# A change to a kernel

A Trainium2 kernel in Tile for eight cores. Each change is traced through the code before it is run; then its result is given, and at the end why.

## The reference

~~~python
import jax, jax.numpy as jnp
from jax import lax
import numpy as np
D_MODEL = 1024
BATCH = 1
SEQ = 256
DEPTH = 2
CHUNK = 64
Q_BLOCK = 128
EPS = 1e-6
N_HEADS = 6
NOPE_DIM = 128
ROPE_DIM = 64
V_DIM = 128
Q_LORA = 384
KV_LORA = 256
ROPE_THETA = 10000.0
ATTN_WIDTH = N_HEADS * V_DIM
POOL_WINDOWS = (2, 4, 8, 16)
N_POOL_GROUPS = len(POOL_WINDOWS)
POOL_GROUP_DIM = 64
POOL_WIDTH = N_POOL_GROUPS * POOL_GROUP_DIM
MIX_WIDTH = ATTN_WIDTH + POOL_WIDTH
IN_COLS = Q_LORA + KV_LORA + ROPE_DIM + POOL_WIDTH
D_FF = 2816
N_EXPERTS = 8
TOP_K = 2
D_FF_EXPERT = 3584
N_DENSE = (DEPTH + 1) // 2
N_MOE = DEPTH // 2
kernel_name = "hybrid_mla_pool_moe_sandwich"
def rms_norm(x, g):
    xf = x.astype(jnp.float32)
    y = xf * lax.rsqrt(jnp.mean(xf * xf, axis=-1, keepdims=True) + EPS)
    return (y * g.astype(jnp.float32)).astype(x.dtype)
def rope_tables(seq):
    inv = 1.0 / (ROPE_THETA ** (jnp.arange(0, ROPE_DIM, 2, dtype=jnp.float32) / ROPE_DIM))
    ang = jnp.arange(seq, dtype=jnp.float32)[:, None] * inv[None, :]
    return jnp.cos(ang), jnp.sin(ang)
def apply_rope(x, cos, sin):
    x1, x2 = jnp.split(x.astype(jnp.float32), 2, axis=-1)
    return jnp.concatenate([x1 * cos - x2 * sin, x2 * cos + x1 * sin], axis=-1).astype(x.dtype)
def chunk_causal_mla(q_nope, q_rope, k_nope, k_rope, v):
    seq = q_nope.shape[1]
    scale = (NOPE_DIM + ROPE_DIM) ** -0.5
    outs = []
    for blk in range(seq // Q_BLOCK):
        q0, q1 = blk * Q_BLOCK, (blk + 1) * Q_BLOCK
        s = (jnp.einsum('bqhd,bkhd->bhqk', q_nope[:, q0:q1], k_nope[:, :q1])
             + jnp.einsum('bqhr,bkr->bhqk', q_rope[:, q0:q1], k_rope[:, :q1])).astype(jnp.float32) * scale
        q_chunk = jnp.arange(q0, q1) // CHUNK
        k_chunk = jnp.arange(q1) // CHUNK
        mask = k_chunk[None, :] <= q_chunk[:, None]
        s = jnp.where(mask[None, None], s, -jnp.inf)
        p = jax.nn.softmax(s, axis=-1).astype(v.dtype)
        outs.append(jnp.einsum('bhqk,bkhd->bqhd', p, v[:, :q1]))
    return jnp.concatenate(outs, axis=1)
def multiscale_pool(u, w, scale):
    b, seq, _ = u.shape
    ug = u.reshape(b, seq, N_POOL_GROUPS, POOL_GROUP_DIM)
    cs = jnp.cumsum(ug.astype(jnp.float32), axis=1)
    cs = jnp.pad(cs, ((0, 0), (1, 0), (0, 0), (0, 0)))
    t = jnp.arange(seq)
    pooled = []
    for g, win in enumerate(POOL_WINDOWS):
        start = jnp.maximum(t + 1 - win, 0)
        sums = cs[:, 1:, g] - jnp.take(cs[:, :, g], start, axis=1)
        cnt = (t + 1 - start).astype(jnp.float32)
        pooled.append(sums / cnt[None, :, None])
    pooled = jnp.stack(pooled, axis=2).astype(u.dtype) - ug
    y = jnp.einsum('bsgc,gcd->bsgd', pooled, w)
    return y.reshape(b, seq, POOL_WIDTH) * scale
def swiglu(h, w_gate, w_up, w_down):
    return (jax.nn.silu(h @ w_gate) * (h @ w_up)) @ w_down
def moe_swiglu(h, w_router, w_gate, w_up, w_down):
    logits = jnp.einsum('bsd,de->bse', h, w_router).astype(jnp.float32)
    top_val, top_idx = lax.top_k(logits, TOP_K)
    gates = jax.nn.softmax(top_val, axis=-1)
    combine = jnp.sum(jax.nn.one_hot(top_idx, N_EXPERTS, dtype=jnp.float32) * gates[..., None],
                      axis=-2).astype(h.dtype)
    out = jnp.zeros_like(h)
    for e in range(N_EXPERTS):
        out = out + combine[..., e:e + 1] * swiglu(h, w_gate[e], w_up[e], w_down[e])
    return out
def setup_float32(seed: int = 0) -> dict:
    key = jax.random.key(0)
    ks = iter(jax.random.split(key, 32))
    f32 = jnp.float32
    def w(shape, fan_in):
        return jax.random.normal(next(ks), shape, f32) * (fan_in ** -0.5)
    def gain(shape):
        return 1.0 + 0.05 * jax.random.normal(next(ks), shape, f32)
    return {
        "x": jax.random.normal(next(ks), (BATCH, SEQ, D_MODEL), f32),
        "attn_pre_g": gain((DEPTH, D_MODEL)),
        "attn_post_g": gain((DEPTH, D_MODEL)),
        "ffn_pre_g": gain((DEPTH, D_MODEL)),
        "ffn_post_g": gain((DEPTH, D_MODEL)),
        "w_in": w((DEPTH, D_MODEL, IN_COLS), D_MODEL),
        "q_norm_g": gain((DEPTH, Q_LORA)),
        "kv_norm_g": gain((DEPTH, KV_LORA)),
        "w_uq": w((DEPTH, Q_LORA, N_HEADS, NOPE_DIM + ROPE_DIM), Q_LORA),
        "w_ukv": w((DEPTH, KV_LORA, N_HEADS, NOPE_DIM + V_DIM), KV_LORA),
        "pool_w": w((DEPTH, N_POOL_GROUPS, POOL_GROUP_DIM, POOL_GROUP_DIM), POOL_GROUP_DIM),
        "pool_scale": gain((DEPTH, POOL_WIDTH)),
        "w_out": w((DEPTH, MIX_WIDTH, D_MODEL), MIX_WIDTH),
        "w_gate_d": w((N_DENSE, D_MODEL, D_FF), D_MODEL),
        "w_up_d": w((N_DENSE, D_MODEL, D_FF), D_MODEL),
        "w_down_d": w((N_DENSE, D_FF, D_MODEL), D_FF),
        "w_router": w((N_MOE, D_MODEL, N_EXPERTS), D_MODEL),
        "w_gate_e": w((N_MOE, N_EXPERTS, D_MODEL, D_FF_EXPERT), D_MODEL),
        "w_up_e": w((N_MOE, N_EXPERTS, D_MODEL, D_FF_EXPERT), D_MODEL),
        "w_down_e": w((N_MOE, N_EXPERTS, D_FF_EXPERT, D_MODEL), D_FF_EXPERT),
    }
def reference_float32(x, attn_pre_g, attn_post_g, ffn_pre_g, ffn_post_g, w_in, q_norm_g, kv_norm_g,
              w_uq, w_ukv, pool_w, pool_scale, w_out, w_gate_d, w_up_d, w_down_d,
              w_router, w_gate_e, w_up_e, w_down_e):
    b, seq, _ = x.shape
    cos, sin = rope_tables(seq)
    splits = [Q_LORA, Q_LORA + KV_LORA, Q_LORA + KV_LORA + ROPE_DIM]
    for l in range(DEPTH):
        h = rms_norm(x, attn_pre_g[l])
        z = h @ w_in[l]
        c_q, c_kv, k_rope, u_pool = jnp.split(z, splits, axis=-1)
        q = jnp.einsum('bsc,chd->bshd', rms_norm(c_q, q_norm_g[l]), w_uq[l])
        q_nope, q_rope = q[..., :NOPE_DIM], q[..., NOPE_DIM:]
        kv = jnp.einsum('bsc,chd->bshd', rms_norm(c_kv, kv_norm_g[l]), w_ukv[l])
        k_nope, v = kv[..., :NOPE_DIM], kv[..., NOPE_DIM:]
        q_rope = apply_rope(q_rope, cos[:, None, :], sin[:, None, :])
        k_rope = apply_rope(k_rope, cos, sin)
        a = chunk_causal_mla(q_nope, q_rope, k_nope, k_rope, v).reshape(b, seq, ATTN_WIDTH)
        p = multiscale_pool(u_pool, pool_w[l], pool_scale[l])
        mix = jnp.concatenate([a, p], axis=-1) @ w_out[l]
        x = x + rms_norm(mix, attn_post_g[l])
        h = rms_norm(x, ffn_pre_g[l])
        if l % 2 == 0:
            i = l // 2
            f = swiglu(h, w_gate_d[i], w_up_d[i], w_down_d[i])
        else:
            i = l // 2
            f = moe_swiglu(h, w_router[i], w_gate_e[i], w_up_e[i], w_down_e[i])
        x = x + rms_norm(f, ffn_post_g[l])
    return x
_drawn_inputs = setup_float32
def setup_float32(seed=0):
    import zlib
    import numpy as np
    out = dict(_drawn_inputs(seed))
    spreads = {}
    factors = {}
    for name, (base, spread) in spreads.items():
        noise = np.random.default_rng([zlib.crc32(name.encode()), seed]).standard_normal(out[name].shape)
        drawn = base * np.exp(spread * noise) if base else spread * noise
        out[name] = __import__('jax').numpy.asarray(drawn.astype(out[name].dtype))
    for name, factor in factors.items():
        out[name] = (out[name] * factor).astype(out[name].dtype)
    return out
def setup_inputs():
    return {k: jnp.asarray(v).astype(jnp.bfloat16) for k, v in setup_float32(0).items()}
def reference(**inputs):
    out = reference_float32(**{k: v.astype(jnp.float32) for k, v in inputs.items()})
    return jax.tree.map(lambda v: v.astype(jnp.bfloat16), out)
~~~

## The kernel

This version passes the check below. Parts that the changes do not touch are left out, as marked.

~~~python
import contextlib
import numpy as np
import concourse.bass as bass
import concourse.tile as tile
from concourse import mybir
BF = mybir.dt.bfloat16
F32 = mybir.dt.float32
F16 = mybir.dt.float16
U32 = mybir.dt.uint32
AF = mybir.ActivationFunctionType
OP = mybir.AluOpType
AX = mybir.AxisListType
# ... lines 13 to 19 stand in the diff
NEG = -1.0e30
def input_shard_spec():
    c8 = ("core_a", "core_b", "hbm")
    return {
        "x": (None, c8, None),
        "w_out": (None, c8, None),
        "w_gate_d": (None, None, c8),
        "w_up_d": (None, None, c8),
        "w_down_d": (None, c8, None),
        "w_gate_e": (None, c8, None, None),
        "w_up_e": (None, c8, None, None),
        "w_down_e": (None, c8, None, None),
    }
def _tables():
# ... lines 34 to 54 left out
    cf = np.zeros((128, 512), np.float32)
    cf[:, 0:128] = qm
    cf[0:64, 128:384] = cosf * SCALE
    cf[64:128, 128:384] = sinf * SCALE
    cf[:, 384:512] = np.arange(128)[None, :]
    pf = np.zeros((8, 128, 76), np.float32)
    pa = np.zeros((8, 128, 768), np.float32)
    t = np.arange(256)
    for c in range(8):
        for h in (0, 64):
            pf[c, h:h + 64, 0:32] = cosf[:, 32 * c:32 * c + 32]
            pf[c, h:h + 64, 32:64] = sinf[:, 32 * c:32 * c + 32]
        pf[c, :, 64] = 1.0 if c < 6 else 0.0
        pf[c, :, 65] = 1.0 if c == 6 else 0.0
        pf[c, :, 66] = 1.0 if c == 7 else 0.0
        pf[c, :, 67 + c] = 1.0
        if c >= 6:
            for half in range(2):
                win = (2, 4, 8, 16)[(c - 6) * 2 + half]
                start = np.maximum(t + 1 - win, 0)
# ... lines 75 to 86 left out
def _body(tc, ins, outs):
# ... lines 88 to 92 left out
    cf_d = nc.inline_tensor(cf_np, name="tab_cf")
    pf_d = nc.inline_tensor(pf_np, name="tab_pf")
    pa_d = nc.inline_tensor(pa_np, name="tab_pa")
    SYNC = mybir.DependencyInfo(mybir.DependencyClass.Sync, mybir.DependencyReason.DATA)
    def after(inst, ev):
        if ev is not None:
            tc.add_manual_dep(inst.ins, ev.ins.name, SYNC, reason="pace")
        return inst
    LNEXP, SILU = "natural_log_exp_and_others", "silu_and_others"
    st = contextlib.ExitStack()
    with st:
        P = st.enter_context(tc.sbuf_pool(name="pers", bufs=1))
# ... lines 105 to 107 left out
        def bank(dt=F32):
            return PS.tile([128, 512 if dt == F32 else 1024], dt, tag="bank", name="bank")
        def ring(pool=None):
            return (pool or GA).tile([128, 12288], BF, tag="ring", name="ring")
        ones = P.tile([128, 128], BF, name="ones")
        nc.vector.memset(ones[:], 1.0)
        epst = P.tile([128, 1], F32, name="epst")
# ... lines 115 to 119 left out
        def warm(n):
            if n > 0:
                sc = bank()
                for _ in range(n):
                    nc.tensor.matmul(sc[:, 0:256], ones[:], fill[:], start=True, stop=True)
        w_in_t = {}
        def load_w_in(l, ev=None):
# ... lines 127 to 132 left out
        def rope_columns(v, ev=None):
            for r in range(2):
                after(nc.gpsimd.tensor_copy(out=v[:, :, 960 + 64 * r:1024 + 64 * r], in_=v[:, :, 640:704]), ev)
                after(nc.gpsimd.tensor_copy(out=v[:, :, 1088 + 64 * r:1120 + 64 * r], in_=v[:, :, 672:704]), ev)
                after(nc.gpsimd.tensor_copy(out=v[:, :, 1120 + 64 * r:1152 + 64 * r], in_=v[:, :, 640:672]), ev)
        xb = P.tile([128, 256], BF, name="xb")
        cb = P.tile([128, 624], BF, name="cb")
        cf = P.tile([128, 512], F32, name="cf")
        qmat = cf[:, 0:128]
        ctab = cf[:, 128:384]
        iota = cf[:, 384:512]
        ident = cb[:, 0:128]
        gnames = ("attn_pre_g", "attn_post_g", "ffn_pre_g", "ffn_post_g")
        grow = P.tile([4, 8, 256], BF, name="grow")
# ... lines 147 to 149 left out
        wsrc = ins["w_in"][0].rearrange("(k p) c -> p k c", p=128)
        nc.sync.dma_start(out=w0[:, :, 384:704], in_=wsrc[:, :, 384:704])
        for q in range(4):
            (nc.scalar if q % 2 == 0 else nc.sync).dma_start(out=xb[q * 32:q * 32 + 32],
                                                             in_=ins["x"][0][:, q * 256:q * 256 + 256])
        nc.scalar.dma_start(out=cf[:, 0:128], in_=cf_d[:, 0:128])
        nc.sync.dma_start(out=cb[:], in_=cb_d[:, :])
        for i, nm in enumerate(gnames):
            nc.gpsimd.dma_start(out=grow[:, 2 * i:2 * i + 2],
                                                           in_=ins[nm].rearrange("l (q j) -> q l j", q=4))
# ... lines 160 to 162 left out
        pid = nc.sync.partition_id()
        head = nc.sync.snap(pid % 6)
        pf = P.tile([128, 76], F32, name="pf")
        nc.sync.dma_start(out=pf[:], in_=pf_d[bass.ds(pid, 1), :, :].rearrange("o p w -> p (o w)"))
        at = {}
        def load_qkv(l, ev=None):
            qg = P.tile([128, 5], BF, name=f"qg{l}")
            after(nc.sync.dma_start(out=qg[:, 0:3], in_=ins["q_norm_g"][l].rearrange("(k p) -> p k", p=128)), ev)
            after(nc.sync.dma_start(out=qg[:, 3:5], in_=ins["kv_norm_g"][l].rearrange("(k p) -> p k", p=128)), ev)
            qgf = P.tile([128, 5], F32, name=f"qgf{l}")
            wuq = P.tile([128, 3, 256], BF, tag="wuq", name=f"wuq{l}")
            after(nc.sync.dma_start(
                out=wuq[:, :, 0:192],
                in_=ins["w_uq"][l].rearrange("(k p) h d -> p k h d", p=128)[:, :, bass.ds(head, 1), :]
                .rearrange("p k o d -> p k (o d)")), ev)
            wkv = P.tile([128, 2, 256], BF, tag="wkv", name=f"wkv{l}")
            after(nc.sync.dma_start(
                out=wkv[:],
                in_=ins["w_ukv"][l].rearrange("(k p) h d -> p k h d", p=128)[:, :, bass.ds(head, 1), :]
                .rearrange("p k o d -> p k (o d)")), ev)
            at["qkv", l] = (wuq, wkv, qgf)
            at["qkv_raw", l] = qg
        def fold_gains(l):
            wuq, wkv, qgf = at["qkv", l]
            fuq = P.tile([128, 3, 256], F16, tag="fuq", name=f"fuq{l}")
            fkv = P.tile([128, 2, 256], F16, tag="fkv", name=f"fkv{l}")
            for k in range(3):
                nc.vector.tensor_scalar(out=fuq[:, k, 0:192], in0=wuq[:, k, 0:192], scalar1=qgf[:, k:k + 1],
                                        scalar2=None, op0=OP.mult)
            for k in range(2):
# ... lines 193 to 222 stand in the diff
            at["rest", l] = wo
# ... lines 224 to 232 stand in the diff
        wdd = dense[:, 5632:8704].rearrange("p (c d) -> p c d", c=3)
        groups = []
        def q_dense(ev):
            after(nc.sync.dma_start(out=wgd, in_=ins["w_gate_d"][0].rearrange("(k p) f -> p k f", p=128)), ev)
            after(nc.sync.dma_start(out=wud, in_=ins["w_up_d"][0].rearrange("(k p) f -> p k f", p=128)), ev)
            after(nc.sync.dma_start(out=wdd[:, 0:2], in_=ins["w_down_d"][0, 0:256].rearrange("(c p) d -> p c d", p=128)), ev)
            after(nc.sync.dma_start(out=wdd[0:96, 2], in_=ins["w_down_d"][0, 256:352]), ev)
        def moe_views(t):
            return (t[:, 0:4096].rearrange("p (k f) -> p k f", k=8),
                    t[:, 4096:8192].rearrange("p (k f) -> p k f", k=8),
                    t[:, 8192:12288].rearrange("p (c d) -> p c d", c=4))
        wgs = ins["w_gate_e"][0, 0].rearrange("(k p) f -> p k f", p=128)
        wus = ins["w_up_e"][0, 0].rearrange("(k p) f -> p k f", p=128)
        wds = ins["w_down_e"][0, 0].rearrange("(c p) d -> p c d", p=128)
        def moe_piece(g, piece, part, ev):
            if piece == 0 and part != 1:
                groups.append(moe_views(ring(GB if g < 4 or g == 6 else GA)))
            a, b, d = groups[g]
            lo, hi = {None: (0, 2), 0: (0, 1), 1: (1, 2)}[part]
            if piece < 8:
# ... lines 253 to 258 left out
                after(nc.sync.dma_start(out=w[:, k, c], in_=src[:, k, g * 512 + c.start:g * 512 + c.stop]), ev)
            else:
                c = slice(512 * lo, 512 * hi)
                after(nc.sync.dma_start(out=d[:, piece - 8, c], in_=wds[:, g * 4 + piece - 8, c]), ev)
        moe_list = [(g, p, None) for g in range(7) for p in range(12)]
        def moe_burst(n, ev):
            while n > 0 and moe_list:
                g, p, part = moe_list.pop(0)
                if part is None and n < 1:
                    moe_list.insert(0, (g, p, 1))
                    part = 0
                n -= 1 if part is None else 0.5
                moe_piece(g, p, part, ev)
        zsend = P.tile([128, 8, 32], F16, name="zsend")
        vp = P.tile([128, 2, 2, 128], F16, name="vp")
        nc.gpsimd.memset(vp[:], 0.0)
        gbt = P.tile([128, 8, 256], BF, name="gbt")
        def gain(i, eng):
            gps = bank()
# ... lines 278 to 282 left out
            else:
                nc.scalar.copy(out=o, in_=gps[:])
        gb = {(nm, l): gbt[:, 2 * i + l] for i, nm in enumerate(gnames) for l in range(2)}
        def coll(dst, src, **kw):
            with tc.collective(replica_groups=G8, shared_outs=[dst], sems=1) as cc:
                (r,) = cc.sems
                inc = cc.remote_dma_broadcast_einops(dst, src, remote_sem=r, **kw)
                cc.wait_inc(r, inc, acquire=[dst])
        def rsqrt_mean(o, tot):
            nc.scalar.activation(out=o, in_=tot, func=AF.Ln, scale=1.0 / 1024, bias=epst[:])
            nc.scalar.activation(out=o, in_=o, func=AF.Exp, scale=-0.5)
        def transposed(h):
            hT = P.tile([128, 2, 4, 32], F16, tag="hT", name="hT")
            pts = [bank(F16) for _ in range(2)]
            for jj in range(2):
                nc.tensor.transpose(pts[jj][:, 0:128], h[:, jj * 128:jj * 128 + 128], idh[:])
            warm(W["tr"])
            nc.scalar.copy(out=hT[:, 0].rearrange("p b c -> p (b c)"), in_=pts[0][:, 0:128])
            ev = nc.vector.tensor_copy(out=hT[:, 1].rearrange("p b c -> p (b c)"), in_=pts[1][:, 0:128])
            return hT, ev
        def jhalf(w, n):
            return w.rearrange("p (q n j) -> p n q j", n=2, q=4)[:, n]
        def summed(recv):
            out_banks = []
            for n in range(2):
                rv = recv[n][:].rearrange("p (b q j) -> p b q j", b=2, q=4)
                pt = bank()
# ... lines 310 to 313 left out
                out_banks.append(pt)
                if n == 0:
                    warm(W["sum"])
            return out_banks
        state = {}
        def residual(recv, gpost, gpre, mid=None):
            pt = summed(recv)
            stat = P.tile([128, 2, 3], F32, tag="stat", name="stat")
            junk = P.tile([128, 256], BF, tag="junk", name="junk")
            junk2 = P.tile([128, 256], F32, tag="junk2", name="junk2")
            u = P.tile([128, 256], F32, tag="u", name="u")
            sp = bank()
            for n in range(2):
                s_ = slice(n * 128, n * 128 + 128)
                nc.vector.tensor_tensor(out=u[:, s_], in0=pt[n][:, 0:128], in1=gpost[:, s_], op=OP.mult)
                nc.scalar.activation(out=junk[:, s_], in_=pt[n][:, 0:128], func=AF.Square, accum_out=stat[:, n, 0:1])
                nc.vector.scalar_tensor_tensor(out=junk2[:, s_], in0=u[:, s_], scalar=2.0, in1=x[:, s_],
                                               op0=OP.mult, op1=OP.mult, accum_out=stat[:, n, 1:2])
                nc.vector.scalar_tensor_tensor(out=junk2[:, s_], in0=u[:, s_], scalar=1.0, in1=u[:, s_],
                                               op0=OP.mult, op1=OP.mult, accum_out=stat[:, n, 2:3])
                warm(W[f"res{n}"])
                nc.tensor.matmul(sp[:, 0:3], qmat, stat[:, n], start=(n == 0), stop=(n == 1))
            if mid is None:
                warm(W["res2"])
            if mid is not None:
                mid[0](u)
                mid[1]()
            r1 = P.tile([128, 1], F32, tag="r1", name="r1")
            ss = P.tile([128, 2], F32, tag="ss", name="ss")
# ... lines 343 to 350 stand in the diff
            nc.vector.scalar_tensor_tensor(out=x[:], in0=u[:], scalar=r1[:], in1=x[:], op0=OP.mult, op1=OP.add)
            h = P.tile([128, 256], F16, tag="h", name="h")
            for n in range(2):
                s_ = slice(n * 128, n * 128 + 128)
                hi = nc.vector.scalar_tensor_tensor(out=h[:, s_], in0=x[:, s_], scalar=r2[:], in1=gpre[:, s_],
                                                    op0=OP.mult, op1=OP.mult)
# ... lines 357 to 369 stand in the diff
                incs = [cc.remote_dma_broadcast_einops(recv[n][:], part[:, n], remote_sem=cc.sems[n],
# ... lines 371 to 424 stand in the diff
            zt = P.tile([128, 4, 8, 32], F16, tag="zt", name="zt")
            zav = zall[:].rearrange("p r (c t) -> p c r t", c=8)
            for ch in range(4):
                nc.vector.tensor_copy(out=zt[:, ch], in_=zav[:, 3 + ch])
            def zb(ch, blk):
                return zt[:, ch - 3, blk * 4:blk * 4 + 4, :].rearrange("p a b -> p (a b)")
            qp = bank()
            for k in range(3):
                nc.tensor.matmul(qp[:, 0:256], fuq[:, k, 0:128], zc(k), start=(k == 0), stop=(k == 2))
            kp = bank()
            for k in range(2):
                nc.tensor.matmul(kp[:, 0:256], fkv[:, k, 0:128], zc(3 + k), start=(k == 0), stop=(k == 1))
            rp = bank()
            for k in range(3):
                nc.tensor.matmul(rp[:, 0:256], fuq[:, k, 128:256], zc(k), start=(k == 0), stop=(k == 2))
            qn = P.tile([128, 256], F16, tag="qn", name="qn")
            nc.scalar.activation(out=qn[:], in_=qp[:, 0:256], func=AF.Copy, scale=SCALE)
            kn = P.tile([128, 256], F16, tag="kn", name="kn")
            nc.scalar.copy(out=kn[:], in_=kp[:, 0:256])
            qr = P.tile([128, 256], F16, tag="qr", name="qr")
            nc.vector.tensor_tensor(out=qr[:], in0=rp[:, 0:256], in1=ctab, op=OP.mult)
            vpp = bank()
            for blk in range(2):
                for k in range(2):
                    nc.tensor.matmul(vpp[:, blk * 128:blk * 128 + 128], zb(3 + k, blk), fkv[:, k, 128:256],
                                     start=(k == 0), stop=(k == 1))
            upp = bank()
            for blk in range(2):
                for k in range(2):
                    nc.tensor.matmul(upp[:, blk * 128:blk * 128 + 128], zb(5 + k, blk), wp[:, k],
                                     start=(k == 0), stop=(k == 1))
            sp2 = {}
            for blk in (1, 0):
                n = 128 if blk == 0 else 256
                sp2[blk] = bank()
                dst = sp2[blk][:, 0:n]
                qs = slice(blk * 128, blk * 128 + 128)
                nc.tensor.matmul(dst, qn[:, qs], kn[:, 0:n], start=True, stop=False)
                nc.tensor.matmul(sp2[blk][:, n - 64:n], cb[0:1, 304:432], cb[0:1, 432:496], start=False, stop=False)
                nc.tensor.matmul(dst, qr[:, qs], zall[:, 0:n // 32, 224:256], start=False, stop=True)
            for h in range(2):
                nc.vector.tensor_copy(
# ... lines 467 to 489 stand in the diff
                    for h in range(2):
                        nc.tensor.matmul(ap[qb][:, 0:128], vp[:, sblk, h, :],
# ... lines 492 to 513 stand in the diff
            if idle is not None:
# ... lines 515 to 520 stand in the diff
        x = P.tile([128, 256], F32, name="x")
        nc.vector.tensor_copy(out=x[:], in_=xb[:])
        idh = P.tile([128, 128], F16, name="idh")
        nc.vector.tensor_copy(out=idh[:], in_=ident)
        warm(W["start"])
        p0 = bank()
        nc.tensor.matmul(p0[:, 0:1], qmat, ss0[:], start=True, stop=True)
        r0 = P.tile([128, 1], F32, tag="r2", name="r0")
        rsqrt_mean(r0[:], p0[:, 0:1])
        tot0 = P.tile([128, 1], F32, tag="tot", name="tot0", bufs=2)
        gain(0, 0)
        warm(W["g0"])
        h = P.tile([128, 256], F16, tag="h", name="h")
        nc.vector.scalar_tensor_tensor(out=h[:], in0=x[:], scalar=r0[:], in1=gb["attn_pre_g", 0], op0=OP.mult, op1=OP.mult)
        hT, _ = transposed(h)
# ... lines 536 to 541 stand in the diff
        def idle0():
            for i in range(1, 4):
                gain(i, 1)
        recv = attention(0, hT, (z0_event, lambda ev: moe_burst(B["a0"], ev)), idle0)
        h, _, _, _ = residual(recv, gb["attn_post_g", 0], gb["ffn_pre_g", 0])
        nc.scalar.preload_act_table_set(SILU)
        hT, ev = transposed(h)
        warm(W["h0"])
        hall = P.tile([128, 8, 256], F16, tag="all", name="hall")
        coll(hall[:], hT[:].rearrange("p a b c -> p (a b c)"), repeat="R p f -> S p R f")
        load_w_in(1, ev)
# ... lines 553 to 555 left out
        moe_burst(B["h0"], ev)
        gT = P.tile([128, 3, 2, 8, 16], BF, tag="gT", name="gT")
        for fc in range(3):
            m = 128 if fc < 2 else 96
            gu = bank()
            for w, o in ((wgd, 0), (wud, 256)):
                for k in range(8):
                    nc.tensor.matmul(gu[0:m, o:o + 256], w[:, k, fc * 128:fc * 128 + m],
                                     hall[:, :, (k % 2) * 128 + (k // 2) * 32:(k % 2) * 128 + (k // 2) * 32 + 32],
                                     start=(k == 0), stop=(k == 7))
            sg = P.tile([128, 512], F32, tag="sg", name="sg")
# ... lines 567 to 581 stand in the diff
        wr = P.tile([128, 8, 8], BF, name="wr")
        after(nc.sync.dma_start(out=wr[:], in_=ins["w_router"][0].rearrange("(k p) e -> p k e", p=128)), e)
        gpk = P.tile([128, 8], BF, name="gpk")
        after(nc.sync.dma_start(out=gpk[:], in_=ins["ffn_pre_g"][1].rearrange("(k p) -> p k", p=128)), e)
        h, _, _, _ = residual(recv, gb["ffn_post_g", 0], gb["attn_pre_g", 1])
        hT, _ = transposed(h)
        wrf = P.tile([128, 8, 8], F32, name="wrf")
        idf = P.tile([128, 128], F32, name="idf")
        lx = P.tile([32, 8], F32, name="lx")
        def logits(t, dst_bank):
            pt = bank()
# ... lines 593 to 597 left out
        def logits_mm(tT, bk):
            for k in range(8):
                nc.tensor.matmul(bk[0:32, 0:8], tT[:, k % 2, k // 2, :], wrf[:, k, :], start=(k == 0), stop=(k == 7))
        def z1_event(ev):
            moe_burst(B["z1"], ev)
            nc.gpsimd.tensor_copy(out=idf[:], in_=ident)
            nc.gpsimd.tensor_tensor(out=wrf[:], in0=wr[:], in1=gpk[:].unsqueeze(2).to_broadcast([128, 8, 8]), op=OP.mult)
        def idle1():
            tT = logits(x, None)
            lb = bank()
            logits_mm(tT, lb)
            nc.vector.tensor_copy(out=lx[:], in_=lb[0:32, 0:8])
        recv = attention(1, hT, (z1_event, lambda ev: moe_burst(B["a1"], ev)), idle1)
# ... lines 611 to 613 left out
        def mid1():
            hold["lb"] = bank()
            logits_mm(hold["tT"], hold["lb"])
        h, hev, r1, r2 = residual(recv, gb["attn_post_g", 1], gb["ffn_pre_g", 1], (mid0, mid1))
        hm = P.tile([128, 4, 2, 256], F16, tag="all", name="hm")
        lg = P.tile([32, 8], F32, name="lg")
        nc.vector.scalar_tensor_tensor(out=lg[:], in0=hold["lb"][0:32, 0:8], scalar=r1[0:32], in1=lx[:], op0=OP.mult, op1=OP.add)
# ... lines 621 to 623 left out
        nc.vector.tensor_tensor(out=gt[:, 0:1], in0=v8[:, 1:2], in1=v8[:, 0:1], op=OP.subtract)
        nc.scalar.activation(out=gt[:, 1:2], in_=gt[:, 0:1], func=AF.Exp, scale=r2[0:32])
# ... lines 626 to 634 left out
        nc.vector.tensor_scalar(out=gt[:, 2:3], in0=gt[:, 1:2], scalar1=1.0, scalar2=None, op0=OP.add)
        gev = nc.vector.tensor_scalar(out=m1[:], in0=iota[0:32, 0:8], scalar1=i8f[:, 1:2], scalar2=gt[:, 1:2], op0=OP.is_equal, op1=OP.mult)
        nc.vector.reciprocal(out=gt[:, 3:4], in_=gt[:, 2:3])
# ... lines 638 to 679 left out
        for half in range(2):
            bk = bank()
# ... lines 682 to 695 left out
        def overflow(ob):
# ... lines 697 to 708 left out
            with tc.For_i(0, 2, 1):
# ... lines 710 to 712 left out
                for half in range(2):
                    bk = bank()
# ... lines 715 to 767 left out
        def gate_up(bk, w, fcs=range(4)):
# ... lines 769 to 777 left out
        def finish_groups():
# ... lines 779 to 781 left out
            for n in range(2):
                yT = P.tile([128, 4, C], BF, tag=f"yT{n}", name=f"yT{n}")
                (nc.vector.tensor_copy if n == 0 else nc.scalar.copy)(
                    out=yT[:].rearrange("p a b -> p (a b)"), in_=yb[n][:, 0:4 * C])
                yt.append(yT)
            return yt
        def turned(yt):
            ys = P.tile([128, 2, 512], BF, tag="zt", name="ys")[0:C]
            for n in range(2):
                tb = bank(BF)
                for q in range(4):
                    nc.tensor.transpose(tb[0:C, q * 128:q * 128 + 128], yt[n][:, q], ident)
                (nc.scalar.copy if n == 0 else nc.vector.tensor_copy)(out=ys[:, n], in_=tb[0:C, 0:512])
            return ys
        prev = None
        for g in range(7):
            wg, wu, wd = groups[g]
            gp = bank()
            gate_up(gp, wg)
            if prev is not None:
                down(g - 1, prev)
            up = [bank(), bank()] if g == 6 else [bank()]
            if g == 6:
                yt = finish_groups()
            gTe = P.tile([128, 4, C], BF, tag="gTe", name="gTe", bufs=2)
            if g < 6:
                gate_up(up[0], wu)
            if g == 0:
                st_ps = bank(F16)
                for b in range(2):
                    nc.tensor.transpose(st_ps[0:C, b * 128:b * 128 + 128], selg[:, b], idh[:])
# ... lines 813 to 822 left out
        for o in (0, 2):
            nc.vector.tensor_tensor(out=gTe[:, o:o + 2].rearrange("p a b -> p (a b)"), in0=sg[:, o * C:(o + 2) * C],
                                    in1=up[o // 2][:, o * C:(o + 2) * C], op=OP.mult)
        ob = []
        for i in range(4):
            bk = bank()
            nc.tensor.matmul(bk[:], selT[:, (i % 2) * 128:(i % 2) * 128 + 128], ys[:, i // 2], start=True, stop=False)
            ob.append(bk)
        ysb = P.tile([C, 2, 4, 128], BF, name="ysb")
        for n in range(2):
            for hf in range(2):
                yd = bank()
                for fc in range(4):
                    nc.tensor.matmul(yd[0:C, 0:256], gTe[:, fc], jhalf(groups[6][2][:, fc], n)[:, 2 * hf:2 * hf + 2],
                                     start=(fc == 0), stop=(fc == 3))
                (nc.scalar.copy if hf == 0 else nc.vector.tensor_copy)(
                    out=ysb[:, n, 2 * hf:2 * hf + 2].rearrange("p a b -> p (a b)"), in_=yd[0:C, 0:256])
# ... lines 840 to 850 stand in the diff
        u = P.tile([128, 256], F32, tag="u", name="uf")
        sp = bank()
        for n in range(2):
            s_ = slice(n * 128, n * 128 + 128)
            nc.scalar.activation(out=junk[:, s_], in_=pt[n][:, 0:128], func=AF.Square, accum_out=ssf[:, n:n + 1])
            nc.vector.tensor_tensor(out=u[:, s_], in0=pt[n][:, 0:128], in1=gb["ffn_post_g", 1][:, s_], op=OP.mult)
            nc.tensor.matmul(sp[:, 0:1], qmat, ssf[:, n:n + 1], start=(n == 0), stop=(n == 1))
        r1 = P.tile([128, 1], F32, tag="r1", name="rf")
        rsqrt_mean(r1[:], sp[:, 0:1])
        xo = P.tile([128, 256], BF, name="xo")
        nc.vector.scalar_tensor_tensor(out=xo[:], in0=u[:], scalar=r1[:], in1=x[:], op0=OP.mult, op1=OP.add)
        xall = P.tile([128, 8, 256], BF, tag="all", name="xall")
# ... lines 863 to 870 left out
~~~

## The check

Each version is built for the chip and then run in the instruction-level simulator with its race detector on. The run must end, and the outputs must be finite and agree with the reference within bounds. A version can fail by a data race, a semaphore race, a deadlock, NaN or inf, wrong values, a read of memory that it has not written, or a refusal by the build. The simulator fills memory that was never written with NaN and refuses most reads of bytes that still belong to an earlier tile. Tile gives a tile its slot at its first write; tiles of one tag take their slots in the order in which the code first writes them, while other ready work may be reordered; a deadlock over slots is found when the kernel is built.

## Change 1, to the kernel above

~~~diff
--- before.py
+++ after.py
@@ -13,7 +13,7 @@
 G8 = [list(range(8))]
 C = 96
 X = 128
-B = dict(z0=0.5, a0=7.5, h0=1.5, f0=11, z1=10, a1=7)
+B = dict(z0=0, a0=7.5, h0=1.5, f0a=0.5, f0=10, z1=10, a1=7)
 W = dict(start=20, g0=9, tr=2, zo=3, z=22, sm=3, av=3, out0=2, out1=4, outf=13, sum=3, res0=4, res1=3, res2=15, h0=18, dn=3, rt=28, ps=4)
 EPS = 1e-6
 SCALE = 192.0 ** -0.5
@@ -193,30 +193,24 @@
                 nc.scalar.activation(out=fkv[:, k], in_=wkv[:, k], func=AF.Copy, scale=qgf[:, 3 + k:4 + k])
             nc.vector.tensor_copy(out=fuq[:, :, 192:224], in_=fuq[:, :, 160:192])
             nc.vector.tensor_copy(out=fuq[:, :, 224:256], in_=fuq[:, :, 128:160])
-            return fuq, fkv
+            pw, psc = at["pool_raw", l]
+            wp = P.tile([128, 2, 128], F16, tag="wp", name=f"wp{l}")
+            for ch in range(2):
+                nc.vector.scalar_tensor_tensor(out=wp[:, ch], in0=pw[:, ch], scalar=pf[:, 65 + ch:66 + ch],
+                                               in1=psc[:, ch * 128:ch * 128 + 128], op0=OP.mult, op1=OP.mult)
+            return fuq, fkv, wp
         def load_pool(l, ev=None):
-            pw = P.tile([128, 2, 128], BF, name=f"pw{l}")
+            pw = P.tile([128, 2, 128], BF, tag="pw", name=f"pw{l}")
             nc.gpsimd.memset(pw[:], 0.0)
             for h in range(2):
                 after(nc.sync.dma_start(out=pw[h * 64:h * 64 + 64, :, h * 64:h * 64 + 64],
                                         in_=ins["pool_w"][l].rearrange("(c h) i d -> h i c d", h=2)[h]), ev)
-            psc = P.tile([128, 2], BF, name=f"psc{l}")
-            after(nc.sync.dma_start(out=psc[:], in_=ins["pool_scale"][l].rearrange("(c p) -> p c", p=128)), ev)
+            psc = P.tile([128, 256], BF, tag="psc", name=f"psc{l}")
+            after(nc.sync.dma_start(out=psc[:], in_=ins["pool_scale"][l].partition_broadcast(128)), ev)
             at["pool_raw", l] = (pw, psc)
         def prepare(l, ev=None):
             rope_columns(w_in_t[l], ev)
             after(nc.gpsimd.tensor_copy(out=at["qkv", l][2][:], in_=at["qkv_raw", l][:]), ev)
-            pw, psc = at["pool_raw", l]
-            wp = P.tile([128, 2, 128], BF, name=f"wp{l}")
-            for ch in range(2):
-                after(nc.gpsimd.tensor_scalar(out=wp[:, ch], in0=pw[:, ch], scalar1=pf[:, 65 + ch:66 + ch],
-                                              scalar2=None, op0=OP.mult), ev)
-            sc = P.tile([128, 1], F32, name=f"sc{l}")
-            pscf = P.tile([128, 2], F32, name=f"pscf{l}")
-            after(nc.gpsimd.tensor_tensor(out=pscf[:], in0=psc[:], in1=pf[:, 65:67], op=OP.mult), ev)
-            nc.gpsimd.tensor_tensor(out=sc[:], in0=pscf[:, 0:1], in1=pscf[:, 1:2], op=OP.add)
-            nc.gpsimd.tensor_tensor(out=sc[:], in0=sc[:], in1=pf[:, 64:65], op=OP.add)
-            at["pool", l] = (wp, sc)
         def load_rest(l, ev=None):
             wo = P.tile([128, 1024], BF, tag="wo", name=f"wo{l}")
             after(nc.sync.dma_start(out=wo[:], in_=ins["w_out"][l]), ev)
@@ -224,9 +218,10 @@
         load_qkv(0)
         load_pool(0)
         prepare(0)
-        nc.sync.dma_start(out=cf[:, 128:512], in_=cf_d[:, 128:512])
         pa = P.tile([128, 768], F16, name="pa")
-        nc.sync.dma_start(out=pa[:], in_=pa_d[bass.ds(pid, 1), :, :].rearrange("o p w -> p (o w)"))
+        def load_tables(ev):
+            after(nc.sync.dma_start(out=cf[:, 128:512], in_=cf_d[:, 128:512]), ev)
+            after(nc.sync.dma_start(out=pa[:], in_=pa_d[bass.ds(pid, 1), :, :].rearrange("o p w -> p (o w)")), ev)
         dense = ring()
         wgd = dense[:, 0:2816].rearrange("p (k f) -> p k f", k=8)
         wud = dense[:, 2816:5632].rearrange("p (k f) -> p k f", k=8)
@@ -343,8 +338,9 @@
             a = P.tile([128, 1], F32, tag="a", name="a")
             r2 = P.tile([128, 1], F32, tag="r2", name="r2")
             tot = P.tile([128, 1], F32, tag="tot", name="tot", bufs=2)
-            rsqrt_mean(r1[:], sp[:, 0:1])
-            nc.vector.tensor_copy(out=ss[:], in_=sp[:, 1:3])
+            nc.scalar.activation(out=r1[:], in_=sp[:, 0:1], func=AF.Ln, scale=1.0 / 1024, bias=epst[:])
+            nc.scalar.copy(out=ss[:], in_=sp[:, 1:3])
+            nc.scalar.activation(out=r1[:], in_=r1[:], func=AF.Exp, scale=-0.5)
             nc.scalar.activation(out=a[:], in_=ss[:, 1:2], func=AF.Identity, scale=r1[:], bias=ss[:, 0:1])
             nc.scalar.activation(out=r2[:], in_=a[:], func=AF.Ln, scale=r1[:], bias=state["tot"][:])
             nc.scalar.activation(out=r2[:], in_=r2[:], func=AF.Exp, scale=-0.5, bias=ln32[:])
@@ -357,13 +353,17 @@
             nc.vector.scalar_tensor_tensor(out=tot[:], in0=a[:], scalar=r1[:], in1=state["tot"][:], op0=OP.mult, op1=OP.add)
             state["tot"] = tot
             return h, hi, r1, r2
-        def send_partials(mms, dt, n_wait=0):
+        def send_partials(mms, dt, parts=2, late=None):
             recv = [P.tile([128, 1024], dt, tag=f"recv{n}", name=f"recv{n}") for n in range(2)]
             part = P.tile([128, 2, 1024], dt, tag="part", name="part")
-            banks = [[mms(b, n) for b in range(2)] for n in range(2)]
-            for n in range(2):
-                nc.vector.tensor_copy(out=part[:, n, 0:512], in_=banks[n][0][:])
-                nc.scalar.copy(out=part[:, n, 512:1024], in_=banks[n][1][:])
+            units = [(n, b, i) for n in range(2) for b in range(2) for i in range(parts)]
+            w = 512 // parts
+            banks = [mms(b, n, i) for n, b, i in units]
+            evs = []
+            for t, (n, b, i) in enumerate(units):
+                o = b * 512 + i * w
+                evs.append((nc.scalar.copy if t % 2 == 0 else nc.vector.tensor_copy)(
+                    out=part[:, n, o:o + w], in_=banks[t][:, 0:w]))
             pace = P.tile([128, 256], BF, tag="junk", name="pace")
             e = nc.scalar.copy(out=pace[:], in_=fill[:])
             with tc.collective(replica_groups=G8, shared_outs=[recv[0][:], recv[1][:]], sems=2) as cc:
@@ -371,54 +371,54 @@
                                                        rearrange="R (S i) c -> S (R i) c") for n in range(2)]
                 for n in range(2):
                     cc.wait_inc(cc.sems[n], incs[n], acquire=[recv[n][:]])
+            if late is not None:
+                late(evs[3 * parts - 1])
             return recv, e
         def perm(t):
             return t.rearrange("p (s b i) -> p b s i", b=2, i=16)
         def attention(l, hT, bursts, idle=None):
             win = w_in_t[l]
-            zp = bank()
-            def zmm(col, c0, m=128):
+            zkv, zq, zr, zu = [bank() for _ in range(4)]
+            def zmm(bk, o, c0):
                 for i, k in enumerate((0, 2, 4, 6, 1, 3, 5, 7)):
-                    nc.tensor.matmul(zp[0:m, col * 32:col * 32 + 32], win[:, k, c0:c0 + m],
+                    nc.tensor.matmul(bk[:, o * 32:o * 32 + 32], win[:, k, c0:c0 + 128],
                                      hT[:, k % 2, k // 2, :], start=(i == 0), stop=(i == 7))
-            zmm(3, 384)
-            zmm(4, 512)
+            zmm(zkv, 0, 384)
+            zmm(zkv, 1, 512)
             for ch in range(3):
-                zmm(ch, ch * 128)
+                zmm(zq, ch, ch * 128)
             sq = P.tile([128, 5, 32], BF, tag="sq", name="sq")
-            nc.scalar.activation(out=sq[:, 3:5].rearrange("p a b -> p (a b)"), in_=zp[:, 96:160], func=AF.Square,
+            nc.scalar.activation(out=sq[:, 3:5].rearrange("p a b -> p (a b)"), in_=zkv[:, 0:64], func=AF.Square,
                                  scale=256 ** -0.5)
-            nc.scalar.activation(out=sq[:, 0:3].rearrange("p a b -> p (a b)"), in_=zp[:, 0:96], func=AF.Square,
+            nc.scalar.activation(out=sq[:, 0:3].rearrange("p a b -> p (a b)"), in_=zq[:, 0:96], func=AF.Square,
                                  scale=384 ** -0.5)
-            zmm(7, 960)
-            zmm(8, 1088)
-            warm(W["zo"])
+            zmm(zr, 0, 960)
+            zmm(zr, 1, 1088)
             sp = bank()
             for ch in (3, 4):
                 nc.tensor.matmul(sp[:, 32:64], ones[:], sq[:, ch], start=(ch == 3), stop=(ch == 4))
             for ch in range(3):
                 nc.tensor.matmul(sp[:, 0:32], ones[:], sq[:, ch], start=(ch == 0), stop=(ch == 2))
-            zmm(5, 704)
-            zmm(6, 832)
+            zmm(zu, 0, 704)
+            zmm(zu, 1, 832)
             rz = P.tile([128, 64], F32, tag="rz", name="rz")
             nc.scalar.activation(out=rz[:], in_=sp[:, 0:64], func=AF.Ln, bias=epst[:])
             nc.scalar.activation(out=rz[:], in_=rz[:], func=AF.Exp, scale=-0.5)
             k1 = P.tile([128, 32], F32, tag="k1", name="k1")
             k2 = P.tile([128, 32], F32, tag="k2", name="k2")
-            nc.vector.tensor_tensor(out=k1[:], in0=zp[:, 224:256], in1=pf[:, 0:32], op=OP.mult)
-            nc.vector.tensor_tensor(out=k2[:], in0=zp[:, 256:288], in1=pf[:, 32:64], op=OP.mult)
+            nc.vector.tensor_tensor(out=k1[:], in0=zr[:, 0:32], in1=pf[:, 0:32], op=OP.mult)
+            nc.vector.tensor_tensor(out=k2[:], in0=zr[:, 32:64], in1=pf[:, 32:64], op=OP.mult)
             nc.vector.tensor_tensor(out=zsend[:, 7, :], in0=k1[:], in1=k2[:], op=OP.add)
-            nc.vector.tensor_tensor(out=zsend[:, 3:5], in0=zp[:, 96:160].rearrange("p (c t) -> p c t", c=2),
+            nc.vector.tensor_copy(out=zsend[:, 5:7].rearrange("p a b -> p (a b)"), in_=zu[:, 0:64])
+            nc.vector.tensor_tensor(out=zsend[:, 3:5], in0=zkv[:, 0:64].rearrange("p (c t) -> p c t", c=2),
                                     in1=rz[:, 32:64].unsqueeze(1).to_broadcast([128, 2, 32]), op=OP.mult)
-            nc.vector.tensor_tensor(out=zsend[:, 0:3], in0=zp[:, 0:96].rearrange("p (c t) -> p c t", c=3),
-                                    in1=rz[:, 0:32].unsqueeze(1).to_broadcast([128, 3, 32]), op=OP.mult)
-            zi = nc.vector.tensor_copy(out=zsend[:, 5:7].rearrange("p a b -> p (a b)"), in_=zp[:, 160:224])
+            zi = nc.vector.tensor_tensor(out=zsend[:, 0:3], in0=zq[:, 0:96].rearrange("p (c t) -> p c t", c=3),
+                                         in1=rz[:, 0:32].unsqueeze(1).to_broadcast([128, 3, 32]), op=OP.mult)
             warm(W["z"])
             zall = P.tile([128, 8, 256], F16, tag="all", name="zall")
             coll(zall[:], zsend[:].rearrange("p a b -> p (a b)"), repeat="R p f -> S p R f")
             bursts[0](zi)
-            fuq, fkv = fold_gains(l)
-            wp, sc = at["pool", l]
+            fuq, fkv, wp = fold_gains(l)
             wo = at["rest", l]
             def zc(ch):
                 return zall[:, :, ch * 32:ch * 32 + 32]
@@ -467,23 +467,17 @@
                     out=vp[:, :, h, h * 64:h * 64 + 64],
                     in_=upp[:, 0:256].rearrange("p (a b) -> p a b", a=2)[:, :, h * 64:h * 64 + 64])
             v = P.tile([128, 2, 128], F16, tag="v", name="v")
-            nc.scalar.copy(out=v[:].rearrange("p a b -> p (a b)"), in_=vpp[:, 0:256])
+            nc.scalar.activation(out=v[:].rearrange("p a b -> p (a b)"), in_=vpp[:, 0:256], func=AF.Copy, scale=pf[:, 64:65])
             mx = P.tile([128, 2], F32, tag="mx", name="mx")
-            sm = P.tile([128, 2], F32, tag="sm", name="sm")
-            ri = P.tile([128, 2], F32, tag="ri", name="ri")
             pe = P.tile([128, 384], F16, tag="pe", name="pe")
             pT = P.tile([128, 384], F16, tag="pT", name="pT")
-            dg = P.tile([128, 2, 128], F16, tag="dg", name="dg")
             for blk in (1, 0):
                 o, n = (0, 128) if blk == 0 else (128, 256)
                 nc.vector.tensor_reduce(out=mx[:, blk:blk + 1], in_=sp2[blk][:, 0:n], axis=AX.X, op=OP.max, negate=True)
                 nc.scalar.activation(out=pe[:, o:o + n], in_=sp2[blk][:, 0:n], func=AF.Exp, bias=mx[:, blk:blk + 1],
-                                     scale=1.0, accum_out=sm[:, blk:blk + 1])
-            for blk in (1, 0):
-                nc.vector.reciprocal(out=ri[:, blk:blk + 1], in_=sm[:, blk:blk + 1])
-                nc.vector.tensor_scalar(out=dg[:, blk], in0=idh[:], scalar1=ri[:, blk:blk + 1],
-                                        scalar2=pf[:, 64:65], op0=OP.mult, op1=OP.mult)
+                                     scale=1.0)
             ap = [bank(), bank()]
+            dn, dn0 = bank(), bank()
             for qb, blocks in ((1, ((0, 1), (1, 2))), (0, ((0, 0),))):
                 first = True
                 for sblk, ai in blocks:
@@ -492,22 +486,30 @@
                                          pa[:, (h * 3 + ai) * 128:(h * 3 + ai + 1) * 128], start=first, stop=False)
                         first = False
             warm(W["sm"])
-            tp = [bank(), bank()]
+            tp = [bank(F16), bank(F16)]
             for i in (1, 2, 0):
-                nc.tensor.matmul(tp[min(i, 1)][:, (i // 2) * 128:(i // 2) * 128 + 128], pe[:, i * 128:i * 128 + 128],
-                                 dg[:, min(i, 1)], start=True, stop=True)
+                nc.tensor.transpose(tp[min(i, 1)][:, (i // 2) * 128:(i // 2) * 128 + 128], pe[:, i * 128:i * 128 + 128],
+                                    idh[:])
             nc.scalar.copy(out=pT[:, 128:384], in_=tp[1][:, 0:256])
-            nc.vector.tensor_copy(out=pT[:, 0:128], in_=tp[0][:, 0:128])
+            nc.scalar.copy(out=pT[:, 0:128], in_=tp[0][:, 0:128])
             aT = P.tile([128, 2, 8, 16], F16, tag="aT", name="aT")
-            nc.tensor.matmul(ap[0][:, 0:128], v[:, 0], pT[:, 0:128], start=False, stop=True)
-            nc.vector.tensor_scalar(out=aT[:, :, 0:4, :], in0=perm(ap[0][:, 0:128]), scalar1=sc[:], scalar2=None, op0=OP.mult)
-            nc.tensor.matmul(ap[1][:, 0:128], v[:, 0], pT[:, 128:256], start=False, stop=False)
-            nc.tensor.matmul(ap[1][:, 0:128], v[:, 1], pT[:, 256:384], start=False, stop=True)
-            nc.scalar.activation(out=aT[:, :, 4:8, :], in_=perm(ap[1][:, 0:128]), func=AF.Copy, scale=sc[:])
+            rb = P.tile([128, 2, 128], F32, tag="junk2", name="rb")
+            for blk in (1, 0):
+                keys = ((0, 128), (1, 256)) if blk else ((0, 0),)
+                dst = dn[:, 0:128] if blk else dn0[:, 0:128]
+                for i, (_, o) in enumerate(keys):
+                    nc.tensor.matmul(dst, om[:], pT[:, o:o + 128], start=(i == 0), stop=False)
+                nc.tensor.matmul(dst, ones[:], pm[:], start=False, stop=True)
+                for i, (sb, o) in enumerate(keys):
+                    nc.tensor.matmul(ap[blk][:, 0:128], v[:, sb], pT[:, o:o + 128], start=False, stop=(i == len(keys) - 1))
+                nc.vector.reciprocal(out=rb[:, blk], in_=dst)
+                nc.vector.tensor_tensor(out=aT[:, :, 4 * blk:4 * blk + 4, :], in0=perm(ap[blk][:, 0:128]),
+                                        in1=perm(rb[:, blk]), op=OP.mult)
             warm(W["av"])
-            def mms(b, n):
+            def mms(b, n, i):
                 bk = bank()
-                nc.tensor.matmul(bk[:], aT[:, b].rearrange("p s i -> p (s i)"), jhalf(wo[:], n), start=True, stop=True)
+                nc.tensor.matmul(bk[:, 0:256], aT[:, b].rearrange("p s i -> p (s i)"),
+                                 jhalf(wo[:], n)[:, 2 * i:2 * i + 2], start=True, stop=True)
                 return bk
             recv, e = send_partials(mms, F16)
             bursts[1](e)
@@ -515,6 +517,10 @@
                 idle()
             warm(W[f"out{l}"])
             return recv
+        om = P.tile([128, 128], F16, name="om")
+        nc.gpsimd.tensor_scalar(out=om[:], in0=ones[:], scalar1=pf[:, 64:65], scalar2=None, op0=OP.mult)
+        pm = P.tile([128, 128], BF, name="pm")
+        nc.gpsimd.tensor_scalar(out=pm[:], in0=ones[:], scalar1=pf[:, 64:65], scalar2=1.0 / 128, op0=OP.subtract, op1=OP.mult)
         ss0 = P.tile([128, 1], F32, name="ss0")
         junk0 = P.tile([128, 256], BF, tag="junk", name="junk0")
         nc.scalar.activation(out=junk0[:], in_=xb[:], func=AF.Square, accum_out=ss0[:])
@@ -536,6 +542,7 @@
         nc.vector.tensor_scalar(out=tot0[:], in0=p0[:, 0:1], scalar1=1024.0 * EPS, scalar2=None, op0=OP.add)
         state["tot"] = tot0
         def z0_event(ev):
+            load_tables(ev)
             load_rest(0, ev)
             q_dense(ev)
             moe_burst(B["z0"], ev)
@@ -567,15 +574,15 @@
             nc.scalar.activation(out=sg[0:m, 0:256], in_=gu[0:m, 0:256], func=AF.Silu)
             nc.vector.tensor_tensor(out=gT[0:m, fc], in0=perm(sg[0:m, 0:256]), in1=perm(gu[0:m, 256:512]), op=OP.mult)
         nc.scalar.preload_act_table_set(LNEXP)
-        def dmms(b, n):
+        def dmms(b, n, i):
             bk = bank()
             for fc in range(3):
                 m = 128 if fc < 2 else 96
-                nc.tensor.matmul(bk[:], gT[0:m, fc, b].rearrange("p s i -> p (s i)"), jhalf(wdd[0:m, fc], n),
-                                 start=(fc == 0), stop=(fc == 2))
+                nc.tensor.matmul(bk[:, 0:256], gT[0:m, fc, b].rearrange("p s i -> p (s i)"),
+                                 jhalf(wdd[0:m, fc], n)[:, 2 * i:2 * i + 2], start=(fc == 0), stop=(fc == 2))
             return bk
         warm(W["dn"])
-        recv, e = send_partials(dmms, BF)
+        recv, e = send_partials(dmms, BF, late=lambda ev: moe_burst(B["f0a"], ev))
         warm(W["outf"])
         prepare(1, e)
         moe_burst(B["f0"], e)
@@ -840,11 +847,11 @@
         total = nc.values_load(cnti[0:1, 0:1], engines=[EN.PE, EN.DVE, EN.Activation, EN.SP, EN.Pool], min_val=0, max_val=256)
         with tc.If(total > C):
             overflow(ob)
-        def smms(b, n):
+        def smms(b, n, i):
             bk = ob[n * 2 + b]
             nc.tensor.matmul(bk[:], selT[:, b * 128:b * 128 + 128], ysb[:, n].rearrange("p a b -> p (a b)"), start=False, stop=True)
             return bk
-        recv, _ = send_partials(smms, BF)
+        recv, _ = send_partials(smms, BF, 1)
         pt = summed(recv)
         junk = P.tile([128, 256], BF, tag="junk", name="junkf")
         ssf = P.tile([128, 2], F32, tag="ssf", name="ssf")
~~~

### Trace

1. Hunks in order.
   - `B`: `z0=0`, new `f0a=0.5`, `f0=10`.
   - `fold_gains` builds `wp` (F16, tag `wp`) from `pw` and `psc` and returns it. `load_pool` gives `pw` and `psc` tags and makes `psc` a [128, 256] broadcast. `prepare` loses `wp`, `sc`, `pscf` and `at["pool", l]`.
   - `load_tables` moves the DMAs of `cf[:, 128:512]` and `pa` into `z0_event`.
   - `residual` copies `ss` on ScalarE between Ln and Exp.
   - `send_partials` gets `parts` and `late`: eight banks of 256 columns by default.
   - The z projection is split over banks `zkv, zq, zr, zu`.
   - The softmax is normalised after the value product, with `om`, `pm`, `dn`, `dn0`, `rb`. `tp` holds F16 transposes and `v` is scaled by `pf[:, 64:65]`.
   - `mms`, `dmms`, `smms` take `i`. `smms` uses `parts=1`.

2. Bursts. With `z0=0` the loop `while n > 0` does nothing.
   - `a0=7.5` issues (0,0) to (0,6), then part 0 of (0,7), and puts (0,7,1) back.
   - `h0=1.5` takes (0,7,1) and (0,8).
   - `f0a=0.5` takes part 0 of (0,9); `groups[0]` has existed since `a0`.
   - `f0=10` takes (0,9,1), (0,10), (0,11), (1,0) to (1,6) and half of (1,7).
   - `z1=10` ends on half of (2,5).
   - `a1=7` takes (2,5,1), (2,6) to (2,11) and part 0 of (3,0).
   That last one appends group 3, since `part != 1`; the later (3,0,1) does not append again. The remaining list is consumed in lines left out. The printed list logic skips no piece and repeats none.

3. Moved tables: is `ctab` or `pa` read before it is written? `bursts[0](zi)` precedes `in1=ctab` at `qr` and the `pa` operand of the pool matmuls in the same function. The earlier matmuls read `qmat = cf[:, 0:128]`, which keeps its early DMA. `zi` depends on `zq` and `rz`, neither of which reads the moved columns, so the manual edge makes no cycle. `iota` is read only in layer 1 code. Closed by the call order in `z0_event`.

4. `wp`. The old path scaled output channel p by `sc`. The new one multiplies column `ch*128 + col` of `wp` by `psc[:, ch*128:ch*128 + 128]`. In `upp` the free index of `wp[:, k]` is the output channel, so the scale meets the same channel, and the window average is linear over tokens. `pf` columns 65 and 66 zero both halves on attention cores and select one half on cores 6 and 7. Operands are SBUF [128,128] tensors and a [128,1] scalar, all starting at partition 0, so the cross-quadrant hazard does not arise. `psc` is a DRAM source repeated over partitions; the Trainium skill allows a DMA source to repeat.

5. Sharing `pw`, `psc`, `wp` under tags. Could layer 1's load overwrite layer 0's data? The last reads of `pw0` and `psc0` are in `fold_gains(0)`, inside `attention(0, ...)`. The layer 1 load is in lines left out. `fold_gains(0)` needs only layer 0 data, and a load of layer 1 traced after it waits for the release. The printed `load_w_in(1, ev)` stands after `attention(0)`, the natural neighbour, but the `load_pool(1)` line itself is unseen. Space falls: `pw`, `wp` and `dg` give back more than `psc`, `om` and `pm` add.

6. z projection. `zkv` columns 0:64 hold chunks 3 and 4, `zq` 0:96 chunks 0 to 2, `zr` the rope pair from 960 and 1088, `zu` 704 and 832. Each reader matches: `sq`, `k1`, `k2`, and the `zsend` slices 3:5, 0:3, 5:7, 7. Does a second `start=True` in a bank damage the first group? The Trainium skill (PSUM) says it clears bits, not data, and the first group has stopped. The data stay. First writes run `zkv, zq, zr, sp, zu, warm`: six banks, each read by instructions independent of later ones.

7. Softmax sign on pool cores. `pm` is `(ones - pf64) * (1/128)`. For core 0 this is 0; for core 6 it is 1/128. `ones.T @ pm` sums 128 partitions, giving 1. A suspected denominator of -1 does not occur, because `in0` is `ones` and is the minuend. On cores 6 and 7 `om` is 0 and `pT` is finite, so `dst` is 1 and `rb` is 1. `v` is 0 there, leaving only the pool part in `ap`. On attention cores the pool part is 0, since `wp` is 0.

8. Denominator on attention cores. `pT[key, query]` makes `om.T @ pT` the key sum per query, repeated over output partitions. Block 1 uses offsets 128 and 256 with `v[:, 0]` and `v[:, 1]`; block 0 uses 0. The transposes place i=1 in `tp[1]` 0:128, i=2 in 128:256 and i=0 in `tp[0]`, and the copies go to `pT[:, 128:384]` and `pT[:, 0:128]`. The row maximum contributes exp(0)=1, so the sum is at least 1 and at most 256; the reciprocal is finite. `pe` is at most 1, well held by F16.

9. Operand legality. The transposes take F16 in and write an F16 bank with `idh` F16, in contiguous runs of 128, which the PSUM page requires for 2-byte transposes. `reciprocal` reads PSUM and writes SBUF. The product has one PSUM input, `ap`, and one SBUF input, `rb`, as the VectorE PSUM rule wants. Both `perm` views are [128,2,4,16], equal to `aT[:, :, 4*blk:4*blk + 4, :]`. `om` and `pm` are made on GpSimd from SBUF only, before `attention` is first called. `rb` shares `junk2` at the same 1024 bytes and is finished before the next `residual`.

10. Accumulation groups. `dst` starts on the first key block and stops on the `pm` matmul. Each matmul pairs equal dtypes: F16 with F16, BF with BF. `ap[blk]` interleaves in another bank, so no start flag touches its bits.

11. Slot deadlock. The pool size is in a line left out; eight 2 KiB banks exist. At the value stage the live set is `ap` twice, `tp` twice, `dn`, `dn0` and a `warm` bank: seven. Earlier banks `qp, kp, rp, vpp, upp, sp2` are freed by copies, the product with `ctab` and exps that need no later bank. In `send_partials` the eight `mms` banks wait only for `ap`, `dn`, `dn0` and `warm`, freed by the `aT` product and matmuls already traced. Each unit is a single bank, and its copy needs only that bank.

12. Copies. Unit (n,b,i) goes to `part[:, n, b*512 + i*256 : +256]`; `jhalf(...)[:, 2*i:2*i+2]` yields q = 2i and 2i+1, the same (b, q, j) order as before. For (1,1,1), offset 768 to 1024. `dmms` has the same indexing. With `parts=1`, `smms` fills `ob[n*2+b]` and copies 512 columns. `late` uses `evs[5]` of eight, a VectorE copy that does not depend on the paced DMA.

13. `residual`: `ss` moves to ScalarE; it reads the same finished `sp[:, 1:3]`, and the reader `a` follows it. `v` with a [128,1] `scale` on Copy is within what ACTIVATE takes. Removed names `sc`, `sm`, `ri`, `dg` have no remaining printed reader.

14. Nothing found fails on the printed lines. The riskiest new access is the reciprocal of `dn` on cores 6 and 7, where `om` is zero; `nc.tensor.matmul(dst, ones[:], pm[:], start=False, stop=True)` makes it 1. Remaining doubt lies in the eight-bank burst and unseen load placement. The forecast is a pass.

Verdict before the run: it passes the check (chance of passing: 87 in 100).

### Result

The version passed the check.

## Why change 1 passed

A near version gave wrong values:

~~~text
AssertionError: relative error 1.380726e+00 > 2e-2
assert 1.3807256609173673 < 0.02
~~~

From that version to this one:

~~~diff
--- before.py
+++ after.py
@@ -521,5 +521,5 @@
         nc.gpsimd.tensor_scalar(out=om[:], in0=ones[:], scalar1=pf[:, 64:65], scalar2=None, op0=OP.mult)
         pm = P.tile([128, 128], BF, name="pm")
-        nc.gpsimd.tensor_scalar(out=pm[:], in0=ones[:], scalar1=pf[:, 64:65], scalar2=-1.0 / 128, op0=OP.subtract, op1=OP.mult)
+        nc.gpsimd.tensor_scalar(out=pm[:], in0=ones[:], scalar1=pf[:, 64:65], scalar2=1.0 / 128, op0=OP.subtract, op1=OP.mult)
         ss0 = P.tile([128, 1], F32, name="ss0")
         junk0 = P.tile([128, 256], BF, tag="junk", name="junk0")
~~~

The easiest place to break was the constant `pm`, which serves as the denominator on the pool cores. `pf[c, :, 64] = 1.0 if c < 6 else 0.0`, so on cores 6 and 7 `om` is zero and `om[:], pT` adds nothing to `dst`. Only `nc.tensor.matmul(dst, ones[:], pm[:], start=False, stop=True)` fills it.

With `op0=OP.subtract`, the expression is `ones` minus `pf[:, 64:65]`, which is 1 there. Multiplied by `1.0 / 128` and summed over 128 partitions, it gives exactly 1. `rb` is then 1, and the pool result in `ap` passes through `aT` unchanged. On cores 0 to 5 the difference is 0, so `pm` adds nothing to the softmax sum.

The near version differs only in `scalar2=-1.0 / 128`. There `dst` and `rb` become -1 on cores 6 and 7, the pool part enters the output projection with its sign flipped, and everything stays finite. That fits `relative error 1.380726e+00 > 2e-2`. On cores 0 to 5 the sign multiplies zero.

The two runs bear out the deciding rule: subtract takes `in0` minus the scalar, and the sign of the second constant carries to the output.

On a chip. No chip run of this version is shown, and a pass in the simulator leaves that open.

The trace in hindsight. The forecast was right. Step 7 decided it: it computed `pm` as 1/128 on core 6, a sum of 1, and ruled out "a suspected denominator of -1", which is exactly the near version's fault.

Step 11 is false in "wait only for `ap`, `dn`, `dn0` and `warm`". With the eight banks it assumes, the eight preceding first writes are two `ap`, two `warm`, two `tp`, `dn` and `dn0`, so the two `tp` banks are waited for as well. The `pT` copies free them, and the reciprocals, not the `aT` product, free `dn` and `dn0`.

Step 6 is false in "each read by instructions independent of later ones": `zkv` and `zq` are last read together with `rz`, which comes from the later bank `sp`. With eight banks the six fit at once, so this does no harm.

Steps 5 and 11 rested on left-out lines: the place of `load_pool(1)` and the size of the bank pool. The pass settles, for this build, that neither closes a cycle.

To carry over. When a mask is folded into a matmul-built denominator, work out the denominator's value and sign on every kind of core, including those where the main term is zero.
